# A change to a kernel

A Trainium2 kernel in Tile. Each change is traced through the code before it is run; then its result is given, and at the end why.

## The inputs

From the reference program:

~~~python
D_MODEL = 1024
BATCH = 1
SEQ = 512
DEPTH = 1
N_HEADS = 8
N_KV_HEADS = 2
HEAD_DIM = 64
GQA_GROUP = N_HEADS // N_KV_HEADS
ATTN_DIM = N_HEADS * HEAD_DIM
KV_DIM = N_KV_HEADS * HEAD_DIM
WINDOW = 128
ATTN_BLOCK = 128
ROT_DIM = HEAD_DIM // 4
ROPE_THETA = 500000.0
CONV_DIM = D_MODEL // 2
CONV_WIDTH = 3
SPLIT_SIZES = (ATTN_DIM, KV_DIM, KV_DIM, CONV_DIM, CONV_DIM, CONV_DIM, D_MODEL, D_MODEL)
PROJ_WIDTH = sum(SPLIT_SIZES)
SPLIT_POINTS = tuple(int(v) for v in np.cumsum(SPLIT_SIZES)[:-1])
N_GROUPS = 4
EXPERTS_PER_GROUP = 8
N_EXPERTS = N_GROUPS * EXPERTS_PER_GROUP
TOP_K = 2
D_FF_EXPERT = D_MODEL // 4
MOE_BLOCK = 128
NORM_EPS = 1e-6
MASK_VALUE = -1e30
DEPTH_2 = 2
GRID_W = 64
Q_BLOCK = 128
ROPE_THETA_2 = 10000.0
EPS = 1e-6
A_HEADS = 8
A_KV_HEADS = 2
B_HEADS = 8
B_Q_RANK = 384
B_KV_RANK = 256
B_NOPE = 64
B_ROPE = 32
B_V = 64
C_HEADS = 16
C_WIN_ROWS = 8
C_WIN_COLS = 16
D_FF = 4 * D_MODEL
A_Q = A_HEADS * HEAD_DIM
A_KV = A_KV_HEADS * HEAD_DIM
def setup_inputs(seed=0):
    out = dict(first_inputs(seed))
    for name, value in second_inputs(seed + 1).items():
        if name != "x":
            out[name + "_2"] = value
    return out
def setup_inputs(seed=0):
    import zlib
    import numpy as np
    out = dict(_drawn_inputs(seed))
    spreads = {}
    factors = {'q_norm_g': 7.567,
     'k_norm_g': 8.0,
     'attn_sink': 8.0,
     'b_router_group': 7.907,
     'b_router_expert': 5.142,
     'norm_mix_2': 4.155,
     'ev_a_q_norm_2': 8.0,
     'ev_a_k_norm_2': 8.0,
     'ev_b_q_norm_2': 8.0,
     'ev_b_kv_norm_2': 8.0,
     'od_rpb_2': 7.115}
    for name, (base, spread) in spreads.items():
        noise = np.random.default_rng([zlib.crc32(name.encode()), seed]).standard_normal(out[name].shape)
        drawn = base * np.exp(spread * noise) if base else spread * noise
        out[name] = __import__('jax').numpy.asarray(drawn.astype(out[name].dtype))
    for name, factor in factors.items():
        out[name] = (out[name] * factor).astype(out[name].dtype)
    return out
~~~

## The kernel

This version passes the check below. Parts that the changes do not touch are left out, as marked.

~~~python
from contextlib import ExitStack
import numpy as np
import concourse.bass as bass
import concourse.tile as tile
from concourse import mybir
F32 = mybir.dt.float32
F32R = mybir.dt.float32r
BF = mybir.dt.bfloat16
I32 = mybir.dt.int32
AF = mybir.ActivationFunctionType
OP = mybir.AluOpType
AX = mybir.AxisListType
# ... lines 13 to 22 left out
        self.tiles = tiles
# ... lines 24 to 26 left out
class Core:
    def __init__(self, ctx, tc, aps):
# ... lines 29 to 32 left out
        self.wp = ctx.enter_context(tc.tile_pool(name="wp", bufs=1))
# ... lines 34 to 42 left out
        self.cur = 0
# ... lines 44 to 89 left out
    def _split(self, upto):
        nc = self.nc
        while self.n_split < len(self.groups) and self.n_split <= upto:
            j, off, n, w, split, last = self.groups[self.n_split]
            if not split or j not in self.raw:
                break
            r = self.raw[j][:, off:off + n]
            h = self.wp.tile([128, SPL], F32R, name="wh", tag="wh", bufs=NSPL)
            l = self.wp.tile([128, SPL], F32R, name="wl", tag="wl", bufs=NSPL)
            nc.scalar.copy(h[:, :n], r)
            self.spl[self.n_split] = (h, l)
            self.lows.append((self.n_split, l[:, :n], r, h[:, :n], j if last else None))
            self.n_split += 1
    def _lows(self, upto=None):
        while self.lows and (upto is None or self.lows[0][0] <= upto):
            _, l, r, h, j = self.lows.pop(0)
            self.nc.vector.tensor_sub(l, r, h)
            if j is not None:
                self._free(j)
    def blk_w(self, ahead=NSPL - 1):
        g = self.cur
        j, off, n, w, split, last = self.groups[g]
        self._lows()
        if self.blk_off == 0:
            self._split(g + ahead)
            self._lows(g)
# ... lines 116 to 118 left out
        if self.blk_off == n:
            del self.spl[g]
            self.cur += 1
            self.blk_off = 0
        return h[:, o:o + w], l[:, o:o + w]
    def take_raw(self):
        j = self.groups[self.cur][0]
        self.cur += 1
        self.n_split = self.cur
# ... lines 128 to 141 left out
        bufs = {"acc": 2, "S": 3, "T": 2, "O": 1}[tag]
# ... lines 143 to 176 left out
        nc.tensor.matmul(acc, wl, xh, start=False, stop=last)
    def block(self, nk, xh, xl, acc, first=True, last=True, x0=0, ahead=NSPL - 1):
# ... lines 179 to 610 left out
def window(c):
# ... lines 612 to 621 left out
    for d in range(NB):
        g0 = GAINS["norm1"] + d
        c.split(xin[:, d], H[:, d], L[:, d], G[:, g0:g0 + 1])
        if d % 2 == 0:
            c._split(d // 2)
            c._lows()
# ... lines 628 to 796 left out
        yield from c.block(7, mh, ml, accs[d], last=False)
# ... lines 798 to 802 left out
        yield from c.block(1, mh, ml, acc, first=False, x0=7)
# ... lines 804 to 840 left out
    c.at, c.pbufs, c.pw = pool, 3, 512
# ... lines 842 to 1074 left out
    c.at, c.pbufs, c.pw = pool, 4, 384
# ... lines 1076 to 1180 left out
NP = 16
# ... lines 1182 to 1206 left out
def moe_order():
    o = []
    for p in range(NP + 1):
        if p < NP:
# ... lines 1211 to 1214 left out
class Moe:
    def __init__(self, c):
# ... lines 1217 to 1230 left out
        self.wl = pool.tile([128, 8, 36], F32R, name="wrl")
# ... lines 1232 to 1236 left out
        self.info = pool.tile([128, 4, NP, NI], BF, name="info")
# ... lines 1238 to 1287 left out
    def route(self, X):
# ... lines 1289 to 1332 left out
        self.idc = self.small("idc", NP)
        self.idg = self.small("idg", NP, dt=I32)
        self.gate = self.small("gate", NP)
        self.rs = self.small("rs", NP)
        self.eg, self.m1, self.m2, self.o1, self.o2, self.ogx, self.counts = eg, m1, m2, o1, o2, ogx, pt
    def gates(self):
# ... lines 1339 to 1370 left out
        nc.gpsimd.tensor_copy(self.info[:, :, :, 6:9], r3[:, :, None, :].to_broadcast([128, 4, NP, 3]))
# ... lines 1372 to 1470 left out
    def beyond(self, X):
        c, nc, tc = self.c, self.c.nc, self.c.tc
        most = nc.values_load(self.most[0:1, 0:1], min_val=0, max_val=T, skip_runtime_bounds_check_because="a count of tokens")
        posd = c.dram.tile([NP, 128, 8], F32, name="posd")
        infod = c.dram.tile([NP, 128, 4 * NI], BF, name="infod")
        with tc.If(most > CAP):
# ... lines 1477 to 1480 left out
            with tc.For_i(0, NP, 1) as i:
# ... lines 1482 to 1505 left out
                    Y = c.slab.tile([128, 2, D], F32R, name="by", tag="H")
                    self.down(ht, wd, gate, [Y[:, 0], Y[:, 1]])
                    C = c.slab.tile([128, T], F32R, name="bc", tag="L")
                    nc.vector.tensor_scalar(C, self.iota, idc, None, op0=OP.is_equal)
                    for d in range(NB):
                        self.comb(X, d, [([Y[:, 0], Y[:, 1]], C)])
    def early(self):
        self.turns += 1
        return self.pool2.tile([128, 4096], F32, name="ey", tag="y%d" % (self.turns % 2))
def moe(c, X, nn, next_g):
    nc = c.nc
    c.mark("moe")
    m = c.moe
    m.pool2 = c.pool(m.es, "moe2")
    c.rings[3] = [m.early, 1, 0]
    c._dma()
    m.route(X)
    ohs = {}
    def onehot(p, n=2):
        ohs[p] = n, m.onehot(n, m.pos[:, :, 2 * p:2 * p + 2 * n])
    def slots(p):
        n, oh = ohs[p]
        m.slots(n, oh, m.idc[:, p:p + n], m.idg[:, p:p + n])
    def slots2(p):
        n, oh = ohs.pop(p)
        m.slots2(n, oh, m.info[:, :, p:p + n], m.gate[:, p:p + n], m.rs[:, p:p + n])
    gather = lambda p: m.gather(m.idg[:, p:p + 1])
    xg = {}
    for p in range(2):
        onehot(p, 1)
        slots(p)
        xg[p] = gather(p)
    m.gates()
    c.rings[4] = [lambda: Row([c.t512() for _ in range(4)]), 1, 0]
    turns = iter(("wh", "wl"))
    def halves():
        tag = next(turns)
        return Row([c.wp.tile([128, SPL], F32, name="we", tag=tag, bufs=NSPL) for _ in range(4)])
    c.rings[3][1] = 2
    c.rings[5] = [halves, 2, 0]
    c._dma(queue=nc.scalar)
    xt = {0: m.turn(xg.pop(0))}
    slots2(0)
    slots2(1)
    C = {}
    Y = {}
    held = []
    def w():
        release()
        j, r = c.take_raw()
        held.append(j)
        if len(c.jobs[j][0].shape) == 3:
            return [r[:, :2048], r[:, 2048:]]
        j, r2 = c.take_raw()
        held.append(j)
        return [r, r2]
    def release():
        while held:
            c._free(held.pop(0))
    comb = lambda q, d: m.comb(X, d, [(Y[q], C[q]), (Y[q + 1], C[q + 1])])
    c.mark("experts")
    onehot(2)
    ht = {}
    for p in range(NP + 1):
        if p < NP:
            hd = m.gu(xt.pop(p), w, m.rs[:, p:p + 1])
            release()
        if p == 0:
            slots(2)
            slots2(2)
        if p + 2 < NP:
            xg[p + 2] = gather(p + 2)
        if p + 1 < NP and p < 1:
            xt[p + 1] = m.turn(xg.pop(p + 1))
        o = p - 1
        q = (o // 2 - 1) * 2
        ds = [] if q < 0 else list(range(4)) if o % 2 == 0 else list(range(4, 8))
        for d in ds[:2]:
            comb(q, d)
        if o >= 0:
            if o == 0:
                y = [m.pool2.tile([128, 4, D], F32R, name="y", tag="y%d" % i) for i in range(2)]
            Y[o] = (y[0][:, o % 4], y[1][:, o % 4])
            m.down(ht.pop(o), w(), m.gate[:, o:o + 1], Y[o])
            release()
            C[o] = m.spread(m.idc[:, o:o + 1], o >= NP - 2)
        if 1 <= p < NP - 1:
            xt[p + 1] = m.turn(xg.pop(p + 1))
        for d in ds[2:]:
            comb(q, d)
        if p < NP:
            ht[p] = m.turn_hid(hd)
        if 1 <= p < 7:
            slots(2 * p + 2)
            slots2(2 * p + 2)
        if p < 6:
            onehot(2 * p + 4)
    m.beyond(X)
    c.mark("lastcomb")
    nn = c.norm_begin(next_g)
    accs = [c.bank(), c.bank()]
    for d in range(NB + 2):
        if d < NB:
            comb(NP - 2, d)
        if 1 <= d <= NB:
            nn[3](d - 1, X[:, d - 1])
            nc.sync.dma_start(c.xdr[:, d - 1], X[:, d - 1])
        if d >= 2:
            for acc in accs:
                for _ in c.block(1, *nn[:2], acc, first=d == 2, last=d == NB + 1, x0=d - 2):
                    pass
    m.es.close()
    return nn[:3], accs
def lay_moe(i):
    o = {}
    wr = np.concatenate([i["w_router_group"][0], i["w_router_expert"][0]], axis=1)
    o["w_r"] = wr.reshape(8, 128, 36).transpose(1, 0, 2)
    o["rbias"] = np.broadcast_to(np.concatenate([i["b_router_group"][0], i["b_router_expert"][0]]), (128, 36))
    gu = np.concatenate([i["w_gate_e"][0], i["w_up_e"][0]], axis=2)
    gu = gu.reshape(NP, 2, 2, 4, 128, 512).transpose(0, 2, 1, 4, 3, 5).reshape(NP, 4, 128, 2048)
    dn = i["w_down_e"][0].reshape(NP, 2, 2, 128, 1024).transpose(0, 1, 3, 2, 4).reshape(NP, 2, 128, 2048)
    o["e_w"] = np.concatenate([gu, dn], axis=1)
    return o
def moe_constants():
    m = np.zeros((128, 664), np.float32)
    p = np.arange(128)
    m[:, :512] = 1 + np.arange(512)
    m[:, 512:640] = p[:, None] < p[None]
    m[:, 640:644] = [4, 3, 2, 1]
    m[:, 644:652] = [8, 7, 6, 5, 4, 3, 2, 1]
    for b in range(4):
        m[:, 652 + 2 * b] = p + 1
        m[:, 653 + 2 * b] = 128 * b
    return {"mcst": m}
def feat3(w):
    return np.concatenate([feat(r) for r in w], axis=1)
def perm(x):
    return x.reshape(x.shape[:-1] + (8, 64)).swapaxes(-1, -2).reshape(x.shape)
def mblocks(w, order, per):
    kb = w.shape[0] // 128
    b = w.reshape(kb, 128, -1, 128).transpose(2, 1, 0, 3)[order]
    n = len(order) // per
    return b.reshape(n, per, 128, kb * 128).transpose(0, 2, 1, 3).reshape(n, 128, per * kb * 128)
def lay_out(w, early=4):
    b = w.reshape(8, 128, 8, 128).transpose(2, 0, 1, 3)
    order = [(d, k) for k in range(7) for d in range(2)] + [(d, k) for d in range(2, early) for k in range(7)]
    order += [(d, 7) for d in range(early)] + [(d, k) for d in range(early, 8) for k in range(8)]
    return np.stack([b[d, k] for d, k in order]).reshape(4, 16, 128, 128).transpose(0, 2, 1, 3).reshape(4, 128, 2048)
def alternate(o):
    o[0] = o[0].reshape(128, 2, 8, 128).transpose(0, 2, 1, 3).reshape(128, -1)
    return o
def lay_window(i):
    w = i["w_in"][0]
    o = {}
    o["w_in_a"] = alternate(mblocks(w, [4, 0, 1, 2, 3, 5, 10, 14, 6, 11, 15, 7, 12, 16, 8, 13, 17, 9], 2))
    o["w_gccp"] = np.concatenate([mblocks(w, list(range(26, 34)), 1),
                                  mblocks(i["w_conv_proj"][0], list(range(8)), 1)], axis=2)
    o["w_in_g"] = mblocks(w, list(range(18, 26)), 2)
    o["w_ap"] = mblocks(i["w_attn_proj"][0], list(range(8)), 4)
    o["w_out"] = lay_out(i["w_out"][0], 2)
    xT = i["x"][0].T.reshape(8, 128, 512).transpose(1, 0, 2)
    o["xT"] = xT
    o["xP"] = perm(xT)
    return o
def lay_gains(i):
    two = lambda v: np.concatenate([v, v])[:, None]
    cols = [feat(i["norm1_g"][0]), feat(i["norm2_g"][0]), feat(i["norm_mix_2"][0]), feat(i["norm_mix_2"][1]),
            feat(i["norm_ffn_2"][0]), feat(i["norm_ffn_2"][1]), feat(i["final_norm_2"]),
            two(i["q_norm_g"][0]), two(i["k_norm_g"][0]), two(i["ev_a_q_norm_2"][0]), two(i["ev_a_k_norm_2"][0]),
            feat(i["ev_b_q_norm_2"][0]), feat(i["ev_b_kv_norm_2"][0]), feat3(i["conv_w"][0]), feat(i["conv_b"][0]),
            np.broadcast_to(i["attn_sink"][0], (128, 8))]
    return np.concatenate(cols, axis=1)
def rope_consts(theta, dim, pos):
    inv = np.power(np.float64(np.float32(theta)), (-np.arange(0, dim, 2, dtype=np.float32) / np.float32(dim)).astype(np.float64))
    ang = (pos.astype(np.float32)[None, :] * inv.astype(np.float32)[:, None]).astype(np.float64)
    cos, sin = np.cos(ang), np.sin(ang)
    return np.concatenate([cos, cos]).astype(np.float32), np.concatenate([-sin, sin]).astype(np.float32)
def constants():
    o = {}
    p = np.arange(128)
    cst = np.zeros((128, 384), np.float32)
    cst[:, :128] = np.eye(128)
    cst[:, 128:256] = 1
    cst[:, 256:384] = (p[:, None] // 64) == (p[None] // 64)
# ... lines 1690 to 1753 left out
~~~

## The check

Each version is built for the chip and then run in the instruction-level simulator with its race detector on. The run must end, and the outputs must be finite and agree with the reference within bounds. A version can fail by a data race, a semaphore race, a deadlock, NaN or inf, wrong values, a read of memory that it has not written, or a refusal by the build. The simulator fills memory that was never written with NaN and refuses most reads of bytes that still belong to an earlier tile. Tile gives a tile its slot at its first write; tiles of one tag take their slots in the order in which the code first writes them, while other ready work may be reordered; a deadlock over slots is found when the kernel is built.

## Change 1, to the kernel above

~~~diff
--- before.py
+++ after.py
@@ -1604,6 +1604,8 @@
     c.mark("lastcomb")
     nn = c.norm_begin(next_g)
     accs = [c.bank(), c.bank()]
+    c._split(c.cur + 1)
+    c._lows()
     for d in range(NB + 2):
         if d < NB:
             comb(NP - 2, d)
~~~

### Trace

1. The single hunk adds `c._split(c.cur + 1)` and `c._lows()` in `moe`, after `accs = [c.bank(), c.bank()]` and before the `d` loop. It touches the `wp` tags `wh` and `wl` (`bufs=NSPL`), the counter `n_split`, the lists `spl` and `lows`, the raw weight tiles, and possibly `_free`. It adds ACT copies and DVE subtractions. No PSUM bank, DRAM tensor or hand-written semaphore is named.

2. State of the counters at the new call. In the expert loop every expert weight goes through `w()`, which calls `take_raw`, and that sets `self.n_split = self.cur`. The last `w()` runs at `p = NP = 16`, `o = 15`. So `n_split == cur` unless `m.beyond(X)` or `norm_begin` moves it; their bodies are partly left out, but the printed parts of `beyond` touch neither. The call with `upto = cur + 1` then visits at most two groups, `cur` and `cur + 1`.

3. Are these groups ones to be split, and are they loaded? In the same loop, at `d == 2`, `c.block(1, *nn[:2], acc, first=d == 2, ...)` consumes weights; its path through `blk_w` runs `_split(g + ahead)` at offset 0 and then needs `spl[g]`. So the passing code already splits group `cur` there. If some raw tile were not yet registered, `j not in self.raw` would break out and the later call would do the work. Neither branch leaves a missing entry.

4. Does the double call split a group twice or out of order? After the new call `n_split = cur + 2`. At `d = 2`, `blk_w` has `g = cur`, runs `_lows()` on an empty list, then `_split(g + NSPL - 1)` resumes at `cur + 2`. Each group gets one `wh` and one `wl`, in the same sequence as before. `del self.spl[g]` still finds its key.

5. Slots of `wh` and `wl`. `halves()` takes four tiles of one tag per call, named `we`, and `turns` has two entries, so one call fills four `wh` slots and another four `wl` slots. Do they still hold expert weights at the insertion point? The ring consumers are the expert matmuls; `w()` and `release()` come before, and the loop ends with `held` empty. Nothing printed in `comb(NP - 2, d)` takes weights: it uses `Y` and `C`. The previous tiles' accessors therefore all precede the new first writes in the code, and their release does not depend on anything after them. No slot cycle arises.

6. Two new `wh` tiles and two `wl` tiles against `NSPL`: the four `we` tiles per tag point to at least four slots, and the default reach `NSPL - 1` means the passing code itself holds `NSPL` groups ahead. Two held for the extra trips `d = 0, 1` stay inside that.

7. Writers before readers. `nc.scalar.copy(h[:, :n], r)` reads the raw tile filled by its DMA; Tile orders it. `tensor_sub(l, r, h)` comes next from `_lows()`, writing `l` before any matmul reads it. All operands are SBUF tiles and the engines are ACT and DVE, legal as at the existing call in `window`, which uses the same pair of calls.

8. Could the ACT copy wait for a DMA that itself waits on later work in the loop? A raw tile in the `y0`/`y1` slots would need `Y` released, but `comb(NP - 2, d)` reads `Y` up to `d = 7`, while the old split already sat at `d = 2`, before `comb` at `d = 3`. That arrangement would have blocked the passing version too, so the first raw tile is not there.

9. Does `_lows()` free a raw job earlier and start a DMA into a slot whose owner is read later? It frees only where `last` is set. `SPL` is about 512 by the four-tile row of 2048 columns, so a 2048-wide job has about four groups; two groups do not end it. Even a shorter job would be freed in the passing code by `blk_w` at `d = 2`, still ahead of most `comb` reads. The ring table for the next phase is left out, so this is not settled to the last detail.

10. Same-engine neighbours: the new ACT copies precede the `comb` and norm work, touching disjoint tiles. Arithmetic is unchanged.

11. Weighing: the work is the same split moved up two trips. The riskiest access is the first write to `wh` after the `we` tiles; `release()` after the last `m.down` closes it. A pass is forecast, with a slot deadlock through an early `_free` as the residual risk.

Verdict before the run: it passes the check (chance of passing: 90 in 100).

### Result

The version passed the check.

## Why change 1 passed

A near version deadlocked:

~~~text
DeadlockException: Deadlock detected!
Tile sl_4838 (needed by I-4747, BassTileConditionalBlock from kernel.py::1476) is waiting for a slot of tag 'wl' of pool 'wp' (bufs=4); only 3 of that tag's slots are held (by wl_4715, wl_4718, wl_4721), but this control-flow block can't start until as many are free as its body uses.
If the tiles on a line above must be live at the same time, raise bufs= for their tag or give some of them another tag.
  line 1752, in kernel: with tile.TileContext(nc) as tc, ExitStack() as ctx:
~~~

From that version to this one:

~~~diff
--- before.py
+++ after.py
@@ -1590,7 +1590,4 @@
             release()
             C[o] = m.spread(m.idc[:, o:o + 1], o >= NP - 2)
-            if p == NP:
-                c._split(c.cur + 2)
-                c._lows()
         if 1 <= p < NP - 1:
             xt[p + 1] = m.turn(xg.pop(p + 1))
@@ -1608,4 +1605,6 @@
     nn = c.norm_begin(next_g)
     accs = [c.bank(), c.bank()]
+    c._split(c.cur + 1)
+    c._lows()
     for d in range(NB + 2):
         if d < NB:
~~~

The place most likely to break is the supply of `wl` slots to the conditional block in `beyond`, `with tc.If(most > CAP):`. The near version put `c._split(c.cur + 2)` and `c._lows()` inside the `p == NP` trip, so up to three groups were split before `m.beyond(X)`. Its message names three held `wl` slots, `wl_4715`, `wl_4718` and `wl_4721`, of `bufs=4`, and a tile `sl_4838` that the block needs from tag `wl`. The rule comes from the message: "this control-flow block can't start until as many are free as its body uses". The readers of those early halves are the `c.block(1, *nn[:2], acc, ...)` matmuls, written after the block, so the halves could not be released before it; that last link is likely, as the message names the holders but not their readers.

This version makes the call after `m.beyond(X)` and after `nn = c.norm_begin(next_g)`. The block therefore comes earlier in the code than the two early `wl` tiles, and since tiles of one tag are first written in code order, it does not wait for their release. The split is then only an earlier start of what `blk_w` does at `d == 2`: `self.n_split` resumes two groups on, and `spl[g]` still exists for `del self.spl[g]`. The reach also fell from `cur + 2` to `cur + 1`, but the position alone already takes the halves out of the block's way.

On a chip. No chip run of this version is shown, and a pass in the simulator leaves that open.

The trace in hindsight. The outcome was reached, but the main risk was missed. Step 5 asked about slots and looked at the `we` tiles, `release()` and `comb`; it did not weigh the call's position after `m.beyond(X)`, whose block takes `wl` slots. Step 11 names the wrong risk in "`release()` after the last `m.down` closes it": the near version also split after that `release()` and still deadlocked; the line that matters is `m.beyond(X)` standing before the new call. Step 6's "at least four slots" is right: the message prints `bufs=4`. Steps 8 and 9 rested on left-out ring tables and group lists, and step 9's `SPL` on a guess from a four-tile row. The pass settles step 9's doubt over an early `_free` for this build.

To carry over. When a prefetch that fills slots of a shared tag is moved, check whether a control-flow block using that tag lies between the fill and the reads: the block needs its slots free before it can start.
